# A change to a kernel

A Trainium2 kernel in raw Bass. Each change is traced through the code before it is run; then its result is given, and at the end why.

## The inputs

From the reference program:

~~~python
D_MODEL = 1024
BATCH = 1
SEQ = 256
DEPTH = 1
CHUNK = 64
EPS = 1e-6
GLA_HEADS = 4
GLA_DK = D_MODEL // 2
GLA_DV = D_MODEL
GLA_HK = GLA_DK // GLA_HEADS
GLA_HV = GLA_DV // GLA_HEADS
GLA_GATE_RANK = 16
GLA_GATE_NORMALIZER = 16.0
SSM_EXPAND = 2
SSM_DINNER = SSM_EXPAND * D_MODEL
SSM_HEADDIM = 64
SSM_HEADS = SSM_DINNER // SSM_HEADDIM
SSM_GROUPS = 8
SSM_HPG = SSM_HEADS // SSM_GROUPS
SSM_DSTATE = 128
SSM_CONV = 4
SSM_CONV_DIM = SSM_DINNER + 2 * SSM_GROUPS * SSM_DSTATE
MOE_GROUPS = 4
MOE_EPG = 8
MOE_EXPERTS = MOE_GROUPS * MOE_EPG
MOE_TOPK = 2
MOE_DFF = 256
N_BRANCH = 2
N_MOD = 6
IN_SIZES = (GLA_DK, GLA_DK, GLA_DV, GLA_DV, GLA_GATE_RANK, SSM_DINNER, SSM_CONV_DIM, SSM_HEADS, N_BRANCH * D_MODEL)
D_IN = GLA_DK + GLA_DK + GLA_DV + GLA_DV + GLA_GATE_RANK + SSM_DINNER + SSM_CONV_DIM + SSM_HEADS + N_BRANCH * D_MODEL
kernel_name = 'hybrid_gla_ssd_hmoe_adaln'
~~~

The reference program's inputs, by name, type and shape:

~~~text
x: float32 [1, 256, 1024]
c: float32 [1, 1024]
ada_w: float32 [1, 1024, 6144]
ada_b: float32 [1, 6144]
norm1_g: float32 [1, 1024]
w_in: float32 [1, 1024, 11312]
gla_w_gk2: float32 [1, 16, 512]
gla_b_gk: float32 [1, 512]
gla_norm_g: float32 [1, 256]
conv_w: float32 [1, 4, 4096]
conv_b: float32 [1, 4096]
dt_bias: float32 [1, 32]
a_log: float32 [1, 32]
d_skip: float32 [1, 32]
ssm_norm_g: float32 [1, 2048]
w_oa: float32 [1, 1024, 1024]
w_ob: float32 [1, 2048, 1024]
w_out: float32 [1, 1024, 1024]
norm2_g: float32 [1, 1024]
router_group_w: float32 [1, 1024, 4]
router_group_b: float32 [1, 4]
router_expert_w: float32 [1, 1024, 32]
router_expert_b: float32 [1, 32]
expert_w1: float32 [1, 4, 8, 1024, 256]
expert_w3: float32 [1, 4, 8, 1024, 256]
expert_w2: float32 [1, 4, 8, 256, 1024]
final_norm_g: float32 [1024]
~~~

## The kernel

This version passes the check below. Parts that the changes do not touch are left out, as marked.

~~~python
from contextlib import ExitStack
import concourse.bass as bass
import numpy as np
from concourse import mybir
F32, F32R, I32 = mybir.dt.float32, mybir.dt.float32r, mybir.dt.int32
ALU = mybir.AluOpType
ACT = mybir.ActivationFunctionType
AX_X = mybir.AxisListType.X
P = 128
T = 256
TT = T // P
D = 1024
KD = D // P
CH = 64
NC = T // CH
# ... lines 16 to 21 left out
CW, HC = 512, 256
# ... lines 23 to 25 left out
W = 64
MOE_SLOTS = 16
JOBS = 2 * T // W
LATE = 3
EARLY_E = E - LATE
ZERO_PARTS = 2 * T // P
FAR = 8 * T
OFF = {}
_at = 0
for _n, _w in (("q", 512), ("k", 512), ("v", 1024), ("g", 1024), ("gk", RANK), ("z", DI), ("xbc", CONV_CH),
               ("dt", SH), ("gate", 2 * D)):
# ... lines 37 to 39 left out
for _n, _w in (("conv_w", 128), ("conv_b", 32), ("ssm_g", 16), ("norm1", 8), ("norm2", 8), ("ada_b", 48), ("c", 8), ("gla_g", 2),
               ("rows", 3 * SH), ("ident", P), ("same", P), ("upto", P), ("after", P), ("earlier", P), ("upto1", CH),
               ("inch", 2 * P), ("count", W + 1), ("w_down", 8), ("tok", 2), ("part", 1)):
# ... lines 43 to 50 left out
BLOCKS = []
for _b in [("xbc", i) for i in range(8)] + [("k", 0), ("q", 0), ("v", 0), ("v", 1), ("g", 0), ("g", 1)]:
    BLOCKS += [_b] + ([("ada", ADA_AFTER[_b])] if _b in ADA_AFTER else [])
BLOCKS += [(_n, i) for _n in ("z", "gate") for i in range(4)]
BLOCKS += [(_n, i) for _n in ("oa", "ob", "out") for i in range(2)]
PIECES = []
for _n, _i in BLOCKS:
    for _h in range(2):
        PIECES += [(_n, _i, _h, r) for r in range(2 if _n == "ob" else 1)]
PIECE_AT = {p_: i for i, p_ in enumerate(PIECES)}
EARLY = [("ada", i, h, 0) for i in ADA_FIRST for h in range(2)]
# ... lines 62 to 70 stand in the diff
    PLAN += [("unit", "xbc", _i)] + ["small"] * (_i == 0)
    if 1 <= _i <= 6:
        PLAN += [("tr", _i - 1, 0), ("tr", _i - 1, 1)]
    if ("xbc", _i - 1) in ADA_AFTER:
        PLAN += [("adc", ADA_AFTER["xbc", _i - 1])]
    if ("xbc", _i) in ADA_AFTER:
        PLAN += [("ada", ADA_AFTER["xbc", _i])]
PLAN += [("unit", "k", 0), ("ada", 7), "acum", ("gklin", 0), ("gklin", 1)]
PLAN += [("unit", "q", 0), ("adc", 7), ("ada", 8), ("gsuf", 0), ("gsuf", 1), "gdec"]
for _i in range(2):
    PLAN += [("unit", "v", _i), ("adc", 8 + _i), ("ada", 9 + _i)] + [("arow", _i, j) for j in range(4)]
PLAN += [("cb", 0), ("cb", 1)]
for _i in range(2):
    PLAN += [("unit", "g", _i), ("adc", 10 + _i)] + [("ada", 11)] * (_i == 0) + [("gU", c, hp) for c in (2 * _i, 2 * _i + 1) for hp in range(2)]
for _i in range(5):
    PLAN += [("unit", "z", _i) if _i < 4 else ("unit", "gate", 0)]
    if _i == 0:
        PLAN += [("gO", t, hp) for t in range(TT) for hp in range(2)]
    else:
        PLAN += [(n, _i - 2, t) for n in ("off", "diag") for t in range(TT) if _i > 1] + [("U", _i - 1, c) for c in range(3)]
PLAN += [("unit", "gate", 1)] + [(n, 3, t) for n in ("off", "diag") for t in range(TT)] + [("oaT", i) for i in range(4)]
# ... lines 92 to 98 stand in the diff
RING_FREED = [(_i, _p) for _p in PIECES[-LOADS:] for _i in (
    [PIECE_AT[_p] % LOADS] + [LOADS + SPLIT_AT[_p] % HIGHS] * (_p in SPLITS[-HIGHS:]))]
PIECES_OF = {}
_at = 0
for _n in PLAN:
    if _n[0] == "unit":
        for _h in range(2):
            _at += 2 if _n[1] == "ob" else 1
            PIECES_OF[_n[1:], _h] = _at
    PIECES_OF[_n] = _at
def trunk(nc, x, final_norm_g, x_t, params, pieces, small_w, gk2_rows, router_w, expert_pieces, out):
    with ExitStack() as ctx:
        def sb(name, *dims):
            return ctx.enter_context(nc.sbuf_tensor(name, [P, *dims], F32))
        rounded = {}
        def sb2(name, *dims):
            with nc.sbuf_tensor(name, [P, *dims], F32) as plain:
                pass
            rounded[name] = ctx.enter_context(nc.sbuf_tensor(name + "_rounded", [P, *dims], F32R))
            return plain
        def sem(name):
            return ctx.enter_context(nc.semaphore(name))
        ring = sb2("ring", SLOTS, KD, HC)
        x_sb = sb2("x_sb", TT, D)
        hT = sb2("hT", KD, T)
        r_kq = sb("r_kq", 2048)
        r_k, r_q = r_kq[:, 0:1024], r_kq[:, 1024:2048]
        r_v = sb2("r_v", 2048)
        g_sb = sb2("g_sb", TT, D)
        r_z = sb2("r_z", 4096)
        r_xs = sb2("r_xs", 4096)
        r_bt = sb2("r_bt", 2048)
# ... lines 131 to 133 left out
        r_st = sb2("r_st", 4096)
        r_pv = sb2("r_pv", 3, 512)
        def view(region, pattern, **kw):
            return region[:].rearrange(pattern, **kw)
        k_tm = view(r_k, "p (t d) -> p t d", t=TT)
        qT = view(r_q, "p (h t) -> p h t", h=GH)
        v_tm = view(r_v, "p (t d) -> p t d", t=TT)
        z_tm = view(r_z, "p (t d) -> p t d", t=TT)
        xT = r_xs[:, 0:2048].rearrange("p (k t) -> p k t", k=KD)
        x_sqT = r_lm[:, 0:2048].rearrange("p (k t) -> p k t", k=KD)
        norm_m, norm_y, norm_s = (r_lm[:, 2048 + i * T:2048 + (i + 1) * T] for i in range(3))
        xs = view(r_xs, "p (t d) -> p t d", t=TT)
        BT = view(r_bt, "p (g t) -> p g t", g=SG)
        CT = view(r_ct, "p (g t) -> p g t", g=SG)
        Btm = view(r_btm, "p (t d) -> p t d", t=TT)
        u_cv = r_lm[:, 0:1024].rearrange("p (b a t) -> p b a t", b=2, a=2)
        acc_cv = r_lm[:, 1024:2048].rearrange("p (b a t) -> p b a t", b=2, a=2)
        xsT = r_lm[:, 2048:4096].rearrange("p (b a t) -> p b a t", b=2, a=4)
        M = view(r_lm, "p (t h s) -> p t h s", t=TT, h=SH)
# ... lines 153 to 159 stand in the diff
        xdt = view(r_v, "p (b t d) -> p b t d", b=2, t=TT)
        xdd = view(r_bt, "p (b t d) -> p b t d", b=2, t=TT)
        y_tmp = view(r_k, "p (b d) -> p b d", b=2)
        y_off = view(r_q, "p (b d) -> p b d", b=2)
        h_f = r_z[:, 0:2048].rearrange("p (k t) -> p k t", k=KD)
        as_k = lambda name: rounded[name][:].rearrange("p t d -> p (t d)").rearrange("p (k t) -> p k t", t=T)
        flat_k = lambda name: rounded[name][:].rearrange("p (k t) -> p k t", t=T)
# ... lines 167 to 174 stand in the diff
        gt2_two = r_q[:, 0:CW]
        diag = r_pv[:, 0:2, :]
        m_tmp = r_pv[:, 2, :]
        h2_parts = rounded["r_ct"][:].rearrange("p (t d) -> p t d", t=TT), rounded["r_v"][:].rearrange(
            "p (t d) -> p t d", t=TT)
        moe_slots = [r_z[:, 0:2048], r_z[:, 2048:4096], view(g_sb, "p t d -> p (t d)"), r_xs[:, 0:2048], r_xs[:, 2048:4096],
                     r_st[:, 2048:4096]] + [ring[:, i].rearrange("p k n -> p (k n)") for i, _ in RING_FREED] + [
                     r_bt[:], view(hT, "p k t -> p (k t)")]
        up_half = lambda s_: moe_slots[s_].rearrange("p (k n) -> p k n", k=KD)
        down_w = lambda s_: moe_slots[s_].rearrange("p (f d) -> p f d", f=2)
        fng = r_k[:, 0:D]
        sq_d = r_lm[:, 0:D]
        x2T = r_lm[:, D:D + KD * T].rearrange("p (k t) -> p k t", k=KD)
        sq_end = r_xs[:, 0:D]
        pickS = rounded["r_pv"][:, 0:2, :].rearrange("p b (t e r) -> p b t e r", t=TT, e=4)
        hsel = view(r_lm, "p (b k e r) -> p b k e r", b=2, k=KD, e=4)
# ... lines 191 to 193 left out
        y_row = r_st[:, 0:2 * CW].rearrange("p (b d) -> p b d", b=2)
        y_two = view(r_z, "p (t c d) -> p t c d", t=TT, c=2)
# ... lines 196 to 200 left out
        early_at = [view(r_v, "p d -> p d"), view(g_sb, "p t d -> p (t d)"), view(r_ct, "p d -> p d"), view(r_btm, "p d -> p d"),
                    view(r_bt, "p d -> p d"), r_st[:, 0:2048], r_xs[:, 2048:4096], view(r_kq, "p d -> p d")]
        early_at = [v.rearrange("p (k n) -> p k n", k=KD) for v in early_at]
        gkT, wgk2 = r_z[0:RANK + 1, 2688:2688 + T], r_z[0:RANK + 1, 2944:2944 + 512]
# ... lines 205 to 233 left out
        ident, same, upto, after, earlier, upto1, count, w_down = (
            par[:, PAR[n][0]:PAR[n][0] + PAR[n][1]] for n in "ident same upto after earlier upto1 count w_down".split())
# ... lines 236 to 253 left out
        hi_ok, lo_ok, half_read, ob_read, ada_read, h_full, h_hi, m_full, m_hi, ob_hi, oa_hi, h_lo = (
            sem(n) for n in ("hi_ok lo_ok half_read ob_read ada_read h_full h_hi m_full m_hi ob_hi oa_hi "
# ... lines 256 to 283 left out
        def mix_wait(eng, name):
            bank, b, turn = mix(name)
            eng.wait_ge(bank_full[b], turn + 1)
            return bank
        def mix_used(name):
            return bank_free[mix(name)[1]]
        def mix_taken(eng, name):
            _, b, turn = mix(name)
            eng.wait_ge(bank_free[b], turn + 1)
        def unit(name, half):
            n = 2 * UNITS.index(name) + half
            return ps[n % 4], n % 4, n // 4
        def unit_wait(eng, name, half):
            bank, b, turn = unit(name, half)
            eng.wait_ge(bank_full[b], turn + 1)
            return bank
        def unit_used(name, half):
            return bank_free[unit(name, half)[1]]
        def unit_taken(eng, name, half):
            _, b, turn = unit(name, half)
            eng.wait_ge(bank_free[b], turn + 1)
        def piece_used(eng, p_):
            kind, i, h, r = p_
            if kind == "ada":
                if h:
                    mix_wait(eng, ("ada", i))
                else:
                    eng.wait_ge(ada_read, ADA_ORDER.index(i) + 1)
            elif p_ in HALVES:
                eng.wait_ge(half_read, HALVES.index(p_) + 1)
            elif p_ in OB_FIRST:
                eng.wait_ge(ob_read, OB_FIRST.index(p_) + 1)
            else:
                unit_wait(eng, (kind, i), h)
# ... lines 318 to 344 left out
        def _(sp):
# ... lines 346 to 353 left out
            for n, p_ in list(enumerate(PIECES))[1:]:
# ... lines 355 to 361 left out
                if p_ == ("oa", 1, 1, 0):
                    unit_wait(sp, ("gate", 3), 1)
# ... lines 364 to 368 left out
            mix_wait(sp, ("obT", 7))
            load_moe(0)
            load_moe(1)
            for h in range(2):
                unit_wait(sp, ("oa", 1), h)
            load_moe(2)
            for h in range(2):
                unit_wait(sp, ("ob", 1), h)
# ... lines 377 to 384 left out
            for t in range(TT):
                unit_wait(sp, ("out", 1), t)
            load_moe(14)
            load_moe(15)
            for j in range(MOE_SLOTS, 3 * E):
                e, part = divmod(j - MOE_SLOTS, 3)
# ... lines 391 to 393 left out
                sp.wait_ge(down_full if part == 2 else up_full, e + 1)
# ... lines 395 to 406 left out
            for t in range(TT):
                for h in range(2):
                    sp.wait_ge(fin_done, 2 * t + h + 1)
                    sp.dma_start(out[0, t * P:(t + 1) * P, h * CW:(h + 1) * CW], x_sb[:, t, h * CW:(h + 1) * CW]).then_inc(
# ... lines 411 to 413 left out
        def _(pool):
            n = [0]
            def link(ins):
                n[0] += 1
                ins.then_inc(s_pool, 1)
                pool.wait_ge(s_pool, n[0])
            nc.gpsimd.memset(ones, 1.0).then_inc(s_ones, 1)
            link(nc.gpsimd.memset(zeros, 0.0))
            unit_wait(pool, ("xbc", 0), 1)
# ... lines 423 to 430 left out
            for j in range(4):
                b = j % 2
                if j == 0:
                    for name in [("gU", NC - 1, 0), ("gU", NC - 1, 1), ("cb", 0), ("cb", 1)]:
                        mix_wait(pool, name)
                if j >= 2:
                    for t in range(TT):
                        mix_wait(pool, ("diag", j - 2, t))
                    mix_wait(pool, ("U", j - 2, 2))
                src = xs[:, :, j * 512:(j + 1) * 512]
# ... lines 441 to 448 left out
            for e in range(EARLY_E):
                pool.wait_ge(idx_ok, e + 1)
                pool.wait_ge(y_out, e + 1)
                pool.indirect_dma_start(
                    out=y_rows[:, :], out_offset=bass.IndirectOffsetOnAxis(ap=idx_i[:, e:e + 1], axis=0), in_=y_row[:, e % 2],
                    in_offset=None, bounds_check=4 * T - 1, oob_is_err=False).then_inc(y_stored[e % 4], 16)
# ... lines 455 to 464 left out
        def _(act):
            n = [0]
            def link(ins):
                n[0] += 1
                ins.then_inc(s_act, 1)
                act.wait_ge(s_act, n[0])
            split = [0]
            def before(name):
                split_to(min(PIECES_OF[name] + AHEAD, len(SPLITS)))
            def split_to(count):
                while split[0] < count:
# ... lines 476 to 481 left out
                    nc.scalar.copy(high_of(p_), slot_of(p_)).then_inc(hi_ok, 1)
# ... lines 483 to 487 left out
            def ada_out(i):
                bank = mix_wait(act, ("ada", i))
                n_ = ADA_ORDER.index(i)
                if n_ >= 2:
                    mix_wait(act, ("adc", ADA_ORDER[n_ - 2]))
                nc.scalar.copy(ada_sum[:, n_ % 2], bank[:]).then_inc(mix_used(("ada", i)), 1)
            for n_ in range(2):
# ... lines 495 to 498 left out
                for i in (2 * n_, 2 * n_ + 1):
                    act.wait_ge(h_full, 2 * i + 2)
                    nc.scalar.copy(h_parts[0][:, 2 * i:2 * i + 2], h_f[:, 2 * i:2 * i + 2]).then_inc(h_hi, 1)
# ... lines 502 to 506 left out
            def conv_silu(g):
                act.wait_ge(conv_done, g + 1)
                if 4 <= g < 8:
                    mix_wait(act, ("tr", g // 2 - 2, 1))
                nc.scalar.activation(silu_out(g), acc_cv[:, g % 2], ACT.Silu).then_inc(silu_done, 1)
            for i in range(8):
                for half in range(2):
                    g = 2 * i + half
                    before((("xbc", i), half))
                    bank = unit_wait(act, ("xbc", i), half)
                    if g >= 2:
                        act.wait_ge(conv_done, g - 1)
                    if g == 0:
                        for a in range(2):
                            ins = nc.scalar.copy(u_cv[:, 0, a], first_unit[a])
                        ins.then_inc(unit_used(("xbc", 0), 0), 1)
                    else:
                        nc.scalar.copy(u_cv[:, g % 2].rearrange("p a t -> p (a t)"), bank[:]).then_inc(
# ... lines 525 to 533 left out
                if 1 <= i <= 6:
                    for t in range(TT):
                        before(("tr", i - 1, t))
                        bank = mix_wait(act, ("tr", i - 1, t))
                        dst = xs[:, t, (i - 1) * 512:i * 512] if i <= 4 else Btm[:, t, (i - 5) * 512:(i - 4) * 512]
                        nc.scalar.copy(dst, bank[:]).then_inc(mix_used(("tr", i - 1, t)), 1)
# ... lines 540 to 542 left out
            for t in range(TT):
                before((("k", 0), t))
                bank = unit_wait(act, ("k", 0), t)
                nc.scalar.copy(k_tm[:, t], bank[:]).then_inc(unit_used(("k", 0), t), 1)
# ... lines 547 to 556 left out
            for t in range(TT):
                before(("gsuf", t))
                bank = mix_wait(act, ("gsuf", t))
                if t:
                    act.wait_ge(kdec_done, t)
                nc.scalar.activation(gsuf_e, bank[:], ACT.Exp, scale=1.0 / 16).then_inc(mix_used(("gsuf", t)), 1)
            before("gdec")
            bank = mix_wait(act, "gdec")
            nc.scalar.activation(gdec[:].rearrange("p h c -> p (h c)"), bank[:, 0:GH * NC], ACT.Exp,
                                 scale=1.0 / 16).then_inc(mix_used("gdec"), 1)
            ada_out(8)
            for h in range(2):
                before((("q", 0), h))
                bank = unit_wait(act, ("q", 0), h)
                nc.scalar.mul(qT[:, 2 * h:2 * h + 2].rearrange("p h t -> p (h t)"), bank[:], HK ** -0.5).then_inc(
                    unit_used(("q", 0), h), 1)
            for i in range(2):
                for t in range(TT):
                    before((("v", i), t))
                    bank = unit_wait(act, ("v", i), t)
                    nc.scalar.copy(v_tm[:, t, i * CW:(i + 1) * CW], bank[:]).then_inc(unit_used(("v", i), t), 1)
                ada_out(9 + i)
                for j in range(4):
                    before(("arow", i, j))
                    mix_taken(act, ("arow", i, j))
                link(nc.scalar.activation(M[:, i], M[:, i], ACT.Abs))
                nc.scalar.activation(M[:, i], M[:, i], ACT.Exp, scale=-1.0).then_inc(L_done, 1)
            for i in range(2):
                for t in range(TT):
                    before((("g", i), t))
                    bank = unit_wait(act, ("g", i), t)
                    nc.scalar.activation(g_sb[:, t, i * CW:(i + 1) * CW], bank[:], ACT.Silu).then_inc(
                        unit_used(("g", i), t), 1)
                if i == 0:
                    ada_out(11)
            def gla_squares():
                for t in range(TT):
                    for hp in range(2):
                        before(("gO", t, hp))
                        bank = mix_wait(act, ("gO", t, hp))
# ... lines 597 to 612 left out
            for i in range(4):
                for t in range(TT):
                    before((("z", i), t))
                    bank = unit_wait(act, ("z", i), t)
                    nc.scalar.activation(z_tm[:, t, i * CW:(i + 1) * CW], bank[:], ACT.Silu).then_inc(
                        unit_used(("z", i), t), 1)
                if i == 0:
                    gla_squares()
                if i >= 3:
                    ssd_squares(i - 3)
            for i in range(4):
# ... lines 624 to 631 stand in the diff
                if i == 1:
                    for j in range(4):
                        before(("oaT", j))
                        bank = mix_wait(act, ("oaT", j))
                        for a in range(2):
                            m = 2 * j + a
                            ins = nc.scalar.mul(oa_parts[0][:, m], bank[:, a * T:(a + 1) * T],
                                                col("gla_g", m % 2))
                        ins.then_inc(oa_hi, 1)
            for i in range(8):
                before(("obT", i))
                bank = mix_wait(act, ("obT", i))
                for a in range(2):
# ... lines 645 to 654 stand in the diff
                    act.wait_ge(x2_done, 2 * i + t + 1)
                    if i or t:
                        act.wait_ge(x2_sq, 2 * i + t)
                    nc.scalar.activation(sq_d[:, 0:CW], x_sb[:, t, i * CW:(i + 1) * CW], ACT.Square,
                                         accum_out=st[:, 2 + 4 * i + t:3 + 4 * i + t]).then_inc(x2_sq, 1)
                for t in range(TT):
                    bank = mix_wait(act, ("x2T", i, t))
                    nc.scalar.copy(x2T[:, 4 * i:4 * i + 4, t * P:(t + 1) * P], bank[:].rearrange("p (k t) -> p k t", k=4)
                                   ).then_inc(mix_used(("x2T", i, t)), 1)
            act.wait_ge(rstd_ok, 1)
            for t in range(TT):
# ... lines 666 to 721 left out
        def _(dve):
            n = [0]
            def link(ins):
                n[0] += 1
                ins.then_inc(s_dve, 1)
                dve.wait_ge(s_dve, n[0])
# ... lines 728 to 740 left out
            def before(name):
                split_to(min(PIECES_OF[name] + AHEAD, len(SPLITS)))
            def split_to(count):
                while split[0] < count:
# ... lines 745 to 747 left out
                    nc.vector.tensor_tensor(low_of(p_), slot_of(p_), high_of(p_).bitcast(F32), ALU.subtract).then_inc(
                        lo_ok, 1)
            def modulation_out(i):
                if i >= 4:
                    before(("adc", i))
                bank = mix_wait(dve, ("adc", i))
                nc.vector.scalar_tensor_tensor(mod[:, 4 * i:4 * i + 4], bank[:, 0:4], 1.0 / 32, col("ada_b", 4 * i, 4), ALU.mult,
                                               ALU.add).then_inc(mix_used(("adc", i)), 1)
            nc.vector.memset(gkT, 1.0).then_inc(ones_done, 1)
            bank = mix_wait(dve, "sumsq")
            ins = nc.vector.tensor_scalar(norm_m, bank[:, 0:T], 1.0 / D, EPS, ALU.mult, ALU.add)
            ins.then_inc(mix_used("sumsq"), 1)
# ... lines 760 to 769 left out
            for n_ in range(2):
# ... lines 771 to 778 left out
                for k in range(4 * n_, 4 * n_ + 4):
                    nc.vector.tensor_scalar(h_f[:, k], xT[:, k], mod[:, 8 + k:9 + k], mod[:, k:k + 1], ALU.mult,
                                            ALU.add).then_inc(h_full, 1)
# ... lines 782 to 786 left out
            def small_out():
                before("small")
                bank = mix_wait(dve, "small")
                dve.wait_ge(ones_done, 1)
                nc.vector.tensor_copy(gkT[0:RANK, :], bank[0:RANK, 0:T])
                nc.vector.tensor_tensor(dt, bank[:, T:T + TT * SH].rearrange("p (t h) -> p t h", t=TT),
                                        rows[:, 0:1, :].to_broadcast([P, TT, SH]), ALU.add).then_inc(mix_used("small"), 1)
# ... lines 794 to 831 left out
            bank = mix_wait(dve, "acum")
            nc.vector.tensor_copy(acum, bank[:, 0:64].rearrange("p (t h) -> p t h", t=TT))
            nc.vector.tensor_copy(dend, bank[:, 64:128].rearrange("p (t h) -> p t h", t=TT))
            nc.vector.tensor_copy(cdec[:].rearrange("p c h -> p (c h)"), bank[:, 128:256]).then_inc(mix_used("acum"), 1)
# ... lines 836 to 838 left out
            for t in range(TT):
                before(("gklin", t))
                bank = mix_wait(dve, ("gklin", t))
                nc.vector.tensor_copy(gk_ls[:, t], bank[:]).then_inc(mix_used(("gklin", t)), 1)
# ... lines 843 to 853 left out
            for t in range(TT):
                if t:
                    for j in range(4):
                        mix_wait(dve, ("arow", t - 1, j))
# ... lines 858 to 864 left out
                for j in range(4):
                    before(("arow", t, j))
                    bank = mix_wait(dve, ("arow", t, j))
                    ins = nc.vector.tensor_tensor(M[:, t, 8 * j:8 * j + 8], bank[:].rearrange("p (h s) -> p h s", s=CH),
                                                  over(acum[:, t, 8 * j:8 * j + 8], CH), ALU.subtract)
                    ins.then_inc(mix_used(("arow", t, j)), 1)
            for t in range(TT):
                before(("cb", t))
                bank = mix_wait(dve, ("cb", t))
# ... lines 874 to 876 left out
                nc.vector.tensor_tensor(Mt, Mt, cb, ALU.mult).then_inc(mix_used(("cb", t)), 1)
            modulation_out(10)
            mix_taken(dve, "gdec")
            for c_ in range(NC):
                if c_ == 2:
                    modulation_out(11)
                for hp in range(2):
                    before(("gU", c_, hp))
                    bank = mix_wait(dve, ("gU", c_, hp))
# ... lines 886 to 895 left out
                    ins.then_inc(mix_used(("gU", c_, hp)), 1)
# ... lines 897 to 903 left out
            for t in range(TT):
                for hp in range(2):
                    bank = mix_wait(dve, ("gO", t, hp))
# ... lines 907 to 911 left out
                    ins.then_inc(mix_used(("gO", t, hp)), 1)
            def ssd_states(j):
                hs = slice(8 * j, 8 * j + 8)
                for c_ in range(3):
                    before(("U", j, c_))
                    bank = mix_wait(dve, ("U", j, c_))
# ... lines 918 to 923 left out
                    ins.then_inc(mix_used(("U", j, c_)), 1)
                    mix_taken(dve, ("U", j, c_))
            def ssd_outputs(j):
                hs = slice(8 * j, 8 * j + 8)
                dve.wait_ge(skip_done, 2 * j + 2)
                for t in range(TT):
                    lo = CH if t == 0 else 0
                    before(("off", j, t))
                    off = mix_wait(dve, ("off", j, t))
                    nc.vector.tensor_tensor(heads(y_off[lo:, t]), heads(off[lo:, :]), over(eacum[lo:, t, hs], SP_),
                                            ALU.mult).then_inc(mix_used(("off", j, t)), 1)
                for t in range(TT):
                    lo = CH if t == 0 else 0
                    before(("diag", j, t))
                    dg = mix_wait(dve, ("diag", j, t))
                    nc.vector.tensor_tensor(y_tmp[:, t], dg[:], xs[:, t, j * 512:(j + 1) * 512], ALU.add).then_inc(
# ... lines 940 to 953 left out
            for i in range(4):
                before(("oaT", i))
                mix_wait(dve, ("oaT", 3))
                bank, _, _ = mix(("oaT", i))
                dve.wait_ge(oa_hi, i + 1)
                for a in range(2):
                    m = 2 * i + a
                    ins = nc.vector.scalar_tensor_tensor(oa_parts[1][:, m], bank[:, a * T:(a + 1) * T],
                                                         col("gla_g", m % 2), oa_parts[0][:, m].bitcast(F32), ALU.mult, ALU.subtract)
                ins.then_inc(mix_used(("oaT", i)), 1)
            for i in range(4, 12):
                mix_taken(dve, ("adc", i))
            link(nc.vector.scalar_tensor_tensor(mod[:, 32:40], mod[:, 32:40], 1.0, col("norm2", 0, 8), ALU.add, ALU.mult))
            def modulation_rows(w):
# ... lines 968 to 972 left out
                for h in range(2):
                    before(("gtb", w, h))
                    bank = mix_wait(dve, ("gtb", w, h))
                    half = slice(h * W, (h + 1) * W)
                    if w == 1:
                        ins = nc.vector.tensor_copy(gt2_two[half], bank[half, :])
                    else:
                        ins = nc.vector.tensor_copy(gt1b[:, h * 512:(h + 1) * 512], bank[:])
                    ins.then_inc(mix_used(("gtb", w, h)), 1)
# ... lines 982 to 990 left out
            for i in range(8):
                before(("obT", i))
                bank = mix_wait(dve, ("obT", i))
                dve.wait_ge(ob_hi, i + 1)
                for a in range(2):
                    m = 2 * i + a
                    ins = nc.vector.scalar_tensor_tensor(ob_parts[1][:, m], bank[:, a * T:(a + 1) * T],
                                                         col("ssm_g", m), ob_parts[0][:, m].bitcast(F32), ALU.mult, ALU.subtract)
                ins.then_inc(mix_used(("obT", i)), 1)
            for i in range(4):
# ... lines 1001 to 1026 stand in the diff
            link(nc.vector.reduce_sum(wsum, wrs.rearrange("p k n -> p n k"), AX_X))
            nc.vector.tensor_tensor(wrs, wr, over(mod[:, 32:40], 36), ALU.mult).then_inc(wrs_ok, 1)
            dve.wait_ge(s_x, 16)
            for i in range(2):
                for t in range(TT):
                    before((("out", i), t))
                    bank = unit_wait(dve, ("out", i), t)
                    xs_ = x_sb[:, t, i * CW:(i + 1) * CW]
                    link(nc.vector.tensor_tensor(m_tmp, bank[:], gt1b[:, i * CW:(i + 1) * CW], ALU.mult))
                    ins = nc.vector.tensor_tensor(xs_, xs_, m_tmp, ALU.add)
                    ins.then_inc(x2_done, 1)
                    dve.wait_ge(x2_done, 2 * i + t + 1)
                if i == 0:
                    bank = mix_wait(dve, "shift")
                    nc.vector.tensor_tensor(rb, rb, bank[:, 0:36], ALU.add).then_inc(mix_used("shift"), 1)
                    mix_taken(dve, "shift")
            dve.wait_ge(x2_sq, 2 * TT)
            link(nc.vector.tensor_tensor(st[:, 2:4], st[:, 2:4], st[:, 6:8], ALU.add))
            rstd(st[:, 2:4], D)
            nc.vector.tensor_copy(st[:, 8:10], st[:, 2:4]).then_inc(rstd_ok, 1)
            for t in range(TT):
                bank = mix_wait(dve, ("router", t))
                nc.vector.scalar_tensor_tensor(lg[:, t], bank[:, 0:36], st[:, 2 + t:3 + t], rb, ALU.mult, ALU.add
                                               ).then_inc(mix_used(("router", t)), 1)
            for t in range(TT):
                mix_taken(dve, ("router", t))
            def low_part(t):
                dve.wait_ge(h2_hi, t + 1)
                nc.vector.scalar_tensor_tensor(h2_parts[1][:, t], x_sb[:, t], st[:, 2 + t:3 + t], h2_parts[0][:, t].bitcast(F32),
                                               ALU.mult, ALU.subtract).then_inc(h2_lo, 1)
# ... lines 1057 to 1061 left out
            def pick(dst, vals, top_):
# ... lines 1063 to 1065 left out
                link(nc.vector.tensor_tensor(dst, tmp, over(top, EG), ALU.is_equal))
            link(nc.vector.reduce_max(top1, lge, AX_X))
            pick(first, lge, top1)
            link(nc.vector.scalar_tensor_tensor(rest, first, -1e30, lge, ALU.mult, ALU.add))
            link(nc.vector.reduce_max(top2, rest, AX_X))
            pick(second, rest, top2)
            link(nc.vector.tensor_tensor(rest, first, second, ALU.add))
# ... lines 1073 to 1094 left out
            bank = mix_wait(dve, "pos")
# ... lines 1096 to 1107 left out
            for m in range(4):
                dve.wait_ge(sel_full, m + 1)
                k = 2 * m + 1
                nc.vector.tensor_scalar(hsel[:, 0, k].rearrange("p e r -> p (e r)"), ps[4 + m][:, 4 * W:8 * W],
                                        mod[:, 32 + k:33 + k], mod[:, 24 + k:25 + k], ALU.mult, ALU.add).then_inc(sel_taken2, 1)
# ... lines 1113 to 1153 left out
            def output_rows(m, e):
                nc.vector.tensor_scalar(idx_i[:, m:m + 1], ps[e % 2][:, 3 * P + m:3 * P + m + 1], -1.0, col("part"), ALU.mult,
                                        ALU.add).then_inc(idx_ok, 1)
# ... lines 1157 to 1208 left out
            with dve.If(extra > 0):
                with dve.Fori(1, extra + 1) as j:
# ... lines 1211 to 1229 left out
                    for t in range(TT):
                        for h in range(2):
                            half = x_sb[:, t, h * CW:(h + 1) * CW]
# ... lines 1233 to 1250 left out
            for t in range(TT):
                if t:
                    add_gathered(t)
                for h in range(2):
                    dve.wait_ge(late_sum, LATE + t)
                    half = x_sb[:, t, h * CW:(h + 1) * CW]
                    nc.vector.tensor_tensor(half, half, ps[4 + 2 * t + h][:], ALU.add).then_inc(y_sum, 1)
            dve.wait_ge(s_fng, 16)
            dve.wait_ge(x3_sq, 2 * TT)
            link(nc.vector.tensor_tensor(st[:, 4:6], st[:, 10:12], st[:, 12:14], ALU.add))
            rstd(st[:, 4:4 + TT], D)
            for t in range(TT):
                for h in range(2):
                    half = slice(h * CW, (h + 1) * CW)
                    nc.vector.scalar_tensor_tensor(x_sb[:, t, half], x_sb[:, t, half], st[:, 4 + t:5 + t], fng[:, half], ALU.mult,
                                                   ALU.mult).then_inc(fin_done, 1)
        @block.tensor
        def _(pe):
# ... lines 1269 to 1280 left out
            def modulation(i, *then_keep):
                bank = begin(("ada", i))
                for h in range(2):
                    p_ = ("ada", i, h, 0)
                    loaded(pe, p_)
                    for k in range(KD):
                        j = k % 4 * 32
                        ins = mm(bank[j:j + 32, h * HC:(h + 1) * HC], c_wide[:, k], slot_of(p_)[:, k], k < 4, k >= 4)
                    ins.then_inc(full(("ada", i)) if h else ada_read, 1)
                    keep_clock(then_keep[h] if then_keep else 0)
            def modulation_columns(i):
                mix_taken(pe, ("ada", i))
# ... lines 1293 to 1296 left out
            def split_product(o, l, r, start, stop):
                for n_, (a_, b_) in enumerate(((0, 0), (0, 1), (1, 0))):
                    ins = mm(o, l[a_], r[b_], start and n_ == 0, stop and n_ == 2)
                return ins
            def parts(p_):
                pe.wait_ge(lo_ok, SPLIT_AT[p_] + 1)
                return high_of(p_), low_of(p_)
            def bank_of(u, half):
                bank, b, turn = unit(u, half)
                if turn:
# ... lines 1307 to 1313 stand in the diff
                        continue
# ... lines 1315 to 1329 stand in the diff
                    for k in range(KD // 2):
                        if a == 0 and k % 2 == 0:
                            pe.wait_ge(h_lo, k // 2 + 1)
                        split_product(first_unit[a], [v[:, k, a * P:(a + 1) * P] for v in w],
                                      [v[:, k] for v in h_parts], k == 0, False)
            def second_half_of_first_unit():
                w = parts(PIECES[0])
                for a in range(2):
                    for k in range(KD // 2, KD):
                        if a == 0 and k % 2 == 0:
                            pe.wait_ge(h_lo, k // 2 + 1)
                        ins = split_product(first_unit[a], [v[:, k, a * P:(a + 1) * P] for v in w],
# ... lines 1342 to 1365 stand in the diff
                            pe.wait_ge(x2_done, t + 1)
                            transposed(("x2T", 0, t), [x_sb[:, t, k * P:(k + 1) * P] for k in range(4)])
            def project(u, src=h_parts):
                (token_major if u[0] in TOKEN_MAJOR else channel_major)(u, src)
            def transposed(name, pieces, rows=P):
                bank = begin(name)
                at = 0
                for src in pieces:
                    ins = nc.tensor.transpose(bank[:, at:at + P], src, ident)
                    at += P
                ins.then_inc(full(name), 1)
            pe.wait_ge(s_ones, 1)
            keep_clock(WARM)
            bank = begin("sumsq")
            for k in range(KD):
                pe.wait_ge(x_sq, k // 4 + 1)
                ins = mm(bank[:, 0:T], ones, x_sqT[:, k], k == 0, k == KD - 1)
# ... lines 1383 to 1396 left out
            for i in range(8):
                project(("xbc", i))
                if i == 0:
                    pe.wait_ge(s_small, 32)
                    bank = begin("small")
                    for k in range(KD):
                        mm(bank[0:RANK, 0:T], wsm[:, k, 0:RANK], h_f[:, k], k == 0, k == KD - 1)
                    for t in range(TT):
                        for k in range(KD):
                            ins = mm(bank[:, T + t * SH:T + (t + 1) * SH], h_f[:, k, t * P:(t + 1) * P], wsm[:, k, RANK:], k == 0,
                                     k == KD - 1)
                    ins.then_inc(full("small"), 1)
                if 1 <= i <= 6:
                    pe.wait_ge(s_const, 16)
                    pe.wait_ge(silu_done, 2 * i)
                    src = xsT[:, (i - 1) % 2] if i <= 4 else BT[:, 4 * (i - 5):4 * (i - 4)]
                    for t in range(TT):
                        transposed(("tr", i - 1, t), [src[:, m, t * P:(t + 1) * P] for m in range(4)])
# ... lines 1415 to 1455 left out
            for t in range(TT):
                bank = begin(("cb", t))
                for g in range(SG):
                    for a in range(2):
                        cs = slice(t * P + a * CH, t * P + (a + 1) * CH)
# ... lines 1461 to 1497 left out
            def ssd_outputs(j):
# ... lines 1499 to 1508 left out
                for t in range(TT):
                    mix_taken(pe, ("cb", t))
                    bank = begin(("diag", j, t))
                    for h in range(8):
                        for b in range(2):
                            part = slice(b * CH, (b + 1) * CH)
# ... lines 1515 to 1597 left out
            def up(halves, bank, rows_, done):
# ... lines 1599 to 1601 left out
                ins.then_inc(done, 1)
            def down(w2, hidden_, bank, done):
# ... lines 1604 to 1607 left out
                ins.then_inc(done, 1)
# ... lines 1609 to 1674 left out
            def scatter(e, t):
# ... lines 1676 to 1679 left out
                for h in range(2):
                    part = slice(h * W, (h + 1) * W)
# ... lines 1682 to 1702 left out
            with pe.If(extra > 0):
                with pe.Fori(1, extra + 1) as j:
# ... lines 1705 to 1719 left out
                    for t in range(TT):
                        for h in range(2):
                            part = slice(h * W, (h + 1) * W)
                            ins = mm(ps[4 + 2 * t + h][:], x_turnW[part, t], y_row[part, 0])
# ... lines 1724 to 1736 left out
            scatter(E - 2, 1)
            down_of(E - 1)
            keep_clock(3, ps[0])
            for t in range(TT):
                scatter(E - 1, t)
def by_partition(w):
    return np.ascontiguousarray(w.reshape(-1, P, w.shape[-1]).transpose(1, 0, 2))
def packed(inputs):
    w_in = inputs["w_in"][0]
    of = {"ada": inputs["ada_w"][0], "oa": inputs["w_oa"][0], "ob": inputs["w_ob"][0], "out": inputs["w_out"][0]}
# ... lines 1747 to 1753 stand in the diff
            pieces[n] = by_partition(w[r * D:(r + 1) * D, at:at + HC])
    small = np.concatenate([w_in[:, OFF["gk"]:OFF["gk"] + RANK], w_in[:, OFF["dt"]:OFF["dt"] + SH]], axis=1)
    experts = np.empty((3 * E, P, KD * HC), np.float32)
    for e in range(E):
        g, i = divmod(e, EG)
        w1, w3, w2 = (by_partition(inputs[n][0, g, i]) for n in ("expert_w1", "expert_w3", "expert_w2"))
        for h in range(2):
            fs = slice(h * P, (h + 1) * P)
            experts[3 * e + h] = np.concatenate([w1[:, :, fs], w3[:, :, fs]], axis=2).reshape(P, -1)
        experts[3 * e + 2] = w2.reshape(P, -1)
    col = {n: inputs[n_][0].reshape(-1, P).T for n, n_ in (("conv_w", "conv_w"), ("conv_b", "conv_b"), ("ssm_g", "ssm_norm_g"),
# ... lines 1765 to 1768 left out
    p_, n_ = np.arange(P)[:, None], np.arange(P)[None]
    chunk = p_ // CH == n_ // CH
    const = {"ident": p_ == n_, "same": chunk, "upto": chunk & (p_ <= n_), "after": chunk & (p_ > n_), "earlier": p_ < n_,
# ... lines 1772 to 1774 left out
             "tok": FAR - 4 * (p_ + P * np.arange(TT)[None]), "part": FAR + p_ // W}
# ... lines 1776 to 1780 left out
    return {"x": inputs["x"], "final_norm_g": inputs["final_norm_g"], "x_t": by_partition(inputs["x"][0].T), "params": params,
            "pieces": pieces, "small_w": by_partition(small),
            "gk2_rows": np.concatenate([inputs["gla_w_gk2"][0], inputs["gla_b_gk"]], axis=0),
            "router_w": np.concatenate([by_partition(router).reshape(P, -1), router_b], axis=1), "expert_pieces": experts}
def kernel(**inputs):
# ... lines 1786 to 1791 left out
    for name, a in laid_out.items():
        arrays[f"in_{name}"] = a
        args.append(nc.dram_tensor(f"in_{name}", a.shape, mybir.dt.from_np(a.dtype), kind="ExternalInput").ap())
    out = nc.dram_tensor("out", inputs["x"].shape, F32, kind="ExternalOutput").ap()
# ... lines 1796 to 1798 left out
~~~

## The check

Each version is built for the chip and then run in the instruction-level simulator with its race detector on. The run must end, and the outputs must be finite and agree with the reference within bounds. A version can fail by a data race, a semaphore race, a deadlock, NaN or inf, wrong values, a read of memory that it has not written, or a refusal by the build. The simulator fills memory that was never written with NaN and refuses most reads of bytes that still belong to an earlier tile.

## Change 1, to the kernel above

~~~diff
--- before.py
+++ after.py
@@ -62,9 +62,9 @@
 SPLITS = [p_ for p_ in PIECES if p_[0] != "ada"]
 SPLIT_AT = {p_: i for i, p_ in enumerate(SPLITS)}
 UNITS = [b_ for b_ in BLOCKS if b_[0] != "ada"]
-TOKEN_MAJOR = ("k", "v", "g", "z", "out")
+TOKEN_MAJOR = ("k", "v", "g", "z", "gate", "oa", "out")
 HALVES = [p_ for p_ in SPLITS if p_[0] in TOKEN_MAJOR and p_[2] == 0]
-OB_FIRST = [p_ for p_ in SPLITS if p_[0] == "ob" and p_[3] == 0]
+OB_FIRST = [p_ for p_ in SPLITS if p_[0] == "ob" and p_[2:] != (1, 1)]
 PLAN = ["sumsq"]
 PLAN += [(n, b) for b in ADA_FIRST for n in ("ada", "adc")]
 for _i in range(8):
@@ -92,7 +92,7 @@
 for _i in range(2):
     PLAN += [("unit", "gate", 2 + _i)] + [("gtb", _i, h) for h in range(2)]
 PLAN += [("unit", "oa", 0)] + [("obT", i) for i in range(8)] + [("unit", "oa", 1)]
-PLAN += [("unit", n, i) for n in ("ob", "out") for i in range(2)]
+PLAN += [("unit", "ob", 0), ("unit", "ob", 1)] + [("mT", i, t) for i in range(2) for t in range(TT)] + [("unit", "out", 0), ("unit", "out", 1)]
 PLAN += ["shift"] + [("x2T", 0, t) for t in range(TT)] + [("router", t) for t in range(TT)] + [("x2T", 1, t) for t in range(TT)] + ["pos"]
 MIX = [n for n in PLAN if n[0] != "unit"]
 MIX_AT = {n: i for i, n in enumerate(MIX)}
@@ -153,7 +153,7 @@
         rhsL = r_st[:, 0:2048].rearrange("p (h s) -> p h s", h=SH)
         gla_st = view(r_st, "p (c h v) -> p c h v", c=NC, h=GH)
         zeros = r_pv[:].rearrange("p a b -> p (a b)")[:, 0:D]
-        gateT = view(r_st, "p (m t) -> p m t", m=2 * KD)
+        gate_tm = view(r_st, "p (t d) -> p t d", t=TT)
         gk_abs = r_pv[:, 0, :]
         gk_sp = r_pv[:, 1, :]
         gsuf_e = r_pv[:, 2, :]
@@ -167,8 +167,8 @@
         h_parts = rounded["hT"][:], as_k("x_sb")
         oa_parts = flat_k("r_btm"), as_k("g_sb")
         ob_parts = flat_k("r_lm"), flat_k("r_xs")
-        mT = view(r_bt, "p (m t) -> p m t", m=KD)
-        m_parts = rounded["hT"][:], flat_k("r_bt")
+        m_tm = view(r_bt, "p (t d) -> p t d", t=TT)
+        m_parts = rounded["hT"][:], flat_k("r_v")
         ada_sum = r_st[:, 3072:4096].rearrange("p (b n) -> p b n", b=2)
         c_wide = r_st[:, 2048:2048 + KD * 32].rearrange("p (k n) -> p k n", k=KD)
         gt1b = view(r_k, "p d -> p d")
@@ -624,8 +624,7 @@
                 for h in range(2):
                     before((("gate", i), h))
                     bank = unit_wait(act, ("gate", i), h)
-                    m = 4 * i + 2 * h
-                    nc.scalar.activation(gateT[:, m:m + 2].rearrange("p m t -> p (m t)"), bank[:], ACT.Sigmoid).then_inc(
+                    nc.scalar.activation(gate_tm[:, h, i * CW:(i + 1) * CW], bank[:], ACT.Sigmoid).then_inc(
                         unit_used(("gate", i), h), 1)
                 if i < 3:
                     ssd_squares(i + 1)
@@ -645,10 +644,12 @@
                     m = 2 * i + a
                     ins = nc.scalar.mul(ob_parts[0][:, m], bank[:, a * T:(a + 1) * T], col("ssm_g", m))
                 ins.then_inc(ob_hi, 1)
-            for i in range(4):
-                before((("ob", i // 2), i % 2))
-                act.wait_ge(m_full, i + 1)
-                nc.scalar.copy(m_parts[0][:, 2 * i:2 * i + 2], mT[:, 2 * i:2 * i + 2]).then_inc(m_hi, 1)
+            for i in range(2):
+                for t in range(TT):
+                    before((("ob", i), 1))
+                    bank = mix_wait(act, ("mT", i, t))
+                    nc.scalar.copy(m_parts[0][:, 4 * i:4 * i + 4, t * P:(t + 1) * P], bank[:].rearrange("p (m n) -> p m n", m=4)
+                                   ).then_inc(m_hi, 1)
             before(PLAN[-1])
             for i in range(2):
                 for t in range(TT):
@@ -1001,26 +1002,30 @@
                 for h in range(2):
                     before((("gate", i), h))
                     unit_taken(dve, ("gate", i), h)
-            for name in ("oa", "ob"):
-                for i in range(2):
-                    for h in range(2):
-                        before(((name, i), h))
-                        bank = unit_wait(dve, (name, i), h)
-                        m = 4 * i + 2 * h
-                        dst = mT[:, m:m + 2].rearrange("p m t -> p (m t)")
-                        if name == "oa":
-                            ins = nc.vector.tensor_tensor(dst, bank[:], gateT[:, m:m + 2].rearrange("p m t -> p (m t)"),
-                                                          ALU.mult)
-                        else:
-                            link(nc.vector.tensor_tensor(m_tmp, bank[:], gateT[:, KD + m:KD + m + 2].rearrange(
-                                "p m t -> p (m t)"), ALU.mult))
-                            nc.vector.tensor_tensor(dst, dst, m_tmp, ALU.add).then_inc(m_full, 1)
-                            dve.wait_ge(m_hi, m // 2 + 1)
-                            ins = nc.vector.tensor_tensor(
-                                m_parts[1][:, m:m + 2].rearrange("p m t -> p (m t)"), dst,
-                                m_parts[0][:, m:m + 2].bitcast(F32).rearrange("p m t -> p (m t)"), ALU.subtract)
-                        ins.then_inc(unit_used((name, i), h), 1)
-                        unit_taken(dve, (name, i), h)
+            for i in range(2):
+                for t in range(TT):
+                    before((("oa", i), t))
+                    bank = unit_wait(dve, ("oa", i), t)
+                    cs = slice(i * CW, (i + 1) * CW)
+                    nc.vector.tensor_tensor(m_tm[:, t, cs], bank[:], gate_tm[:, t, cs], ALU.mult).then_inc(
+                        unit_used(("oa", i), t), 1)
+                    unit_taken(dve, ("oa", i), t)
+            for i in range(2):
+                for t in range(TT):
+                    before((("ob", i), t))
+                    bank = unit_wait(dve, ("ob", i), t)
+                    cs = slice(i * CW, (i + 1) * CW)
+                    nc.vector.tensor_tensor(m_tmp, bank[:], gate_tm[:, t, D + i * CW:D + (i + 1) * CW], ALU.mult).then_inc(
+                        unit_used(("ob", i), t), 1)
+                    unit_taken(dve, ("ob", i), t)
+                    nc.vector.tensor_tensor(m_tm[:, t, cs], m_tm[:, t, cs], m_tmp, ALU.add).then_inc(m_full, 1)
+                    dve.wait_ge(m_full, 2 * i + t + 1)
+                for t in range(TT):
+                    bank = mix_wait(dve, ("mT", i, t))
+                    dve.wait_ge(m_hi, 2 * i + t + 1)
+                    part = (slice(None), slice(4 * i, 4 * i + 4), slice(t * P, (t + 1) * P))
+                    nc.vector.tensor_tensor(m_parts[1][part], bank[:].rearrange("p (m n) -> p m n", m=4),
+                                            m_parts[0][part].bitcast(F32), ALU.subtract).then_inc(mix_used(("mT", i, t)), 1)
             dve.wait_ge(s_wr, 16)
             shift_w = wr.rearrange("p k n -> p n k")
             link(nc.vector.tensor_tensor(wrs, wr, over(mod[:, 24:32], 36), ALU.mult))
@@ -1307,7 +1312,6 @@
                     pe.wait_ge(bank_free[b], turn)
                 return bank, bank_full[b]
             def channel_major(u, src):
-                n_r = 2 if u[0] == "ob" else 1
                 for half in range(2):
                     if u == ("xbc", 0) and half == 0:
                         second_half_of_first_unit()
@@ -1315,15 +1319,12 @@
                     if u == ("xbc", 1) and half == 0:
                         unit_taken(pe, ("xbc", 0), 0)
                     bank, done = bank_of(u, half)
+                    w = parts((*u, half, 0))
                     for a in range(2):
-                        for r in range(n_r):
-                            w = parts((*u, half, r))
-                            for k in range(KD):
-                                ins = split_product(bank[:, a * T:(a + 1) * T], [v[:, k, a * P:(a + 1) * P] for v in w],
-                                                    [v[:, r * KD + k] for v in src], r == 0 and k == 0,
-                                                    r == n_r - 1 and k == KD - 1)
-                            if a == 1:
-                                ins.then_inc(done if r == n_r - 1 else ob_read, 1)
+                        for k in range(KD):
+                            ins = split_product(bank[:, a * T:(a + 1) * T], [v[:, k, a * P:(a + 1) * P] for v in w],
+                                                [v[:, k] for v in src], k == 0, k == KD - 1)
+                    ins.then_inc(done, 1)
             def first_half_of_first_unit():
                 w = parts(PIECES[0])
                 for a in range(2):
@@ -1342,24 +1343,33 @@
                                             [v[:, k] for v in h_parts], False, k == KD - 1)
                 _, done = bank_of(("xbc", 0), 0)
                 ins.then_inc(done, 1)
-            def merged(k):
-                unit_taken(pe, ("ob", k // 4), k // 2 % 2)
+            def merged_turned(i, t):
+                pe.wait_ge(m_full, 2 * i + t + 1)
+                transposed(("mT", i, t), [m_tm[:, t, m * P:(m + 1) * P] for m in range(4 * i, 4 * i + 4)])
             def token_major(u, src):
-                for half in range(2):
-                    w = [v.rearrange("p a b -> p (a b)").rearrange("p (k n) -> p k n", n=CW) for v in parts((*u, half, 0))]
+                pieces_ = [(*u, h, r) for h in range(2) for r in range(2 if u[0] == "ob" else 1)]
+                for n_p, p_ in enumerate(pieces_):
+                    w = [v.rearrange("p a b -> p (a b)").rearrange("p (k n) -> p k n", n=CW) for v in parts(p_)]
+                    last = n_p == len(pieces_) - 1
                     for t in range(TT):
                         bank, done = bank_of(u, t)
+                        if u == ("out", 0):
+                            mix_taken(pe, ("mT", n_p, t))
                         for kh in range(KD // 2):
-                            k = half * KD // 2 + kh
-                            if u == ("out", 0) and t == 0 and k % 2 == 0:
-                                merged(k)
+                            k = n_p * KD // 2 + kh
                             ins = split_product(bank[:], [v[:, k, t * P:(t + 1) * P] for v in src], [v[:, kh] for v in w],
-                                                k == 0, k == KD - 1)
-                        if half:
+                                                k == 0, last and kh == KD // 2 - 1)
+                        if last:
                             ins.then_inc(done, 1)
                         elif t:
-                            ins.then_inc(half_read, 1)
-                    if u == ("out", 1) and half == 0:
+                            ins.then_inc(ob_read if u[0] == "ob" else half_read, 1)
+                        if u == ("out", 0) and n_p == 0 and t == 0:
+                            for tt in range(TT):
+                                merged_turned(1, tt)
+                    if u == ("ob", 1) and n_p == 0:
+                        for t in range(TT):
+                            merged_turned(0, t)
+                    if u == ("out", 1) and n_p == 0:
                         pe.wait_ge(wrs_ok, 1)
                         mm(begin("shift")[:, 0:36], ones, wsum).then_inc(full("shift"), 1)
                         for t in range(TT):
@@ -1747,7 +1757,10 @@
     pieces = np.empty((len(EARLY) + len(PIECES), P, KD, HC), np.float32)
     for n, (kind, i, h, r) in enumerate(EARLY + PIECES):
         w, at = (of[kind], 0) if kind in of else (w_in, OFF[kind])
-        if kind in TOKEN_MAJOR:
+        if kind == "ob":
+            rows_ = slice((2 * h + r) * D // 2, (2 * h + r + 1) * D // 2)
+            pieces[n] = by_partition(w[rows_, i * CW:(i + 1) * CW]).reshape(P, KD, HC)
+        elif kind in TOKEN_MAJOR:
             pieces[n] = by_partition(w[h * D // 2:(h + 1) * D // 2, at + i * CW:at + (i + 1) * CW]).reshape(P, KD, HC)
         else:
             at += i * CW + h * HC
~~~

### Trace

**Step 1. The diff, hunk by hunk.**
- `TOKEN_MAJOR` gains "gate" and "oa", not "ob". `HALVES` grows by 4 gate and 2 oa entries. `OB_FIRST` becomes three pieces per ob unit, six in all.
- `PLAN` puts four `("mT", i, t)` names between unit ob 1 and unit out 0, so `MIX` has four more bank turns.
- `gateT` becomes `gate_tm` over the same `r_st`. `mT` becomes `m_tm` over the same `r_bt`. `m_parts[1]` moves from `r_bt` to `r_v`.
- ACT writes the sigmoid to `gate_tm`, then copies the mT banks into `m_parts[0]`, incrementing `m_hi`.
- DVE forms `m_tm` token by token, increments `m_full`, then subtracts from the mT banks into `m_parts[1]`.
- `channel_major` loses `n_r`, the r loop and the `ob_read` increment.
- `merged` becomes `merged_turned`. `token_major` takes four pieces for "ob", increments `ob_read`, and issues the transposes.
- `packed` lays ob out as 512 rows by 512 columns per piece.

**Step 2. Semaphore counts for gate and oa.**
`HALVES` lists the h = 0 piece of each token-major unit in `SPLITS` order. `token_major` gives one `half_read` per unit, at n_p = 0 and t = 1. For ("gate", 0) the pieces are (h 0, r 0) and (h 1, r 0): n_p = 0 gives `half_read`, and n_p = 1 gives `done` at each t. ("out", 1) behaves the same way. The counts agree, and the h = 1 piece falls to `unit_wait(eng, (kind, i), h)` with h = 1, the bank finished last.

**Step 3. Gate layout in `r_st`.**
`gate_tm[:, 1, 0:512]` is columns 2048 to 2559, which gate 0 did not write before. `c_wide` sits at 2048 to 2303 and `ada_sum` at 3072 to 4095. Could ACT overwrite them too soon? Their last printed PE readers are ada 11 and adc 11, planned with the g units. ACT runs `gla_squares` during z 0, and its `mix_wait(act, ("gO", t, hp))` needs a later PE matmul. The Trainium skill says matmuls start and complete in program order, so a completed gO matmul covers both readers. Gate 0 comes after z 3 on ACT. No printed fault here.

**Step 4. Layout of ob weights.**
Piece (h, r) holds rows (2h + r)·512 to (2h + r + 1)·512. `by_partition` gives [128, 4, 512], reshaped to [128, 8, 256], and `token_major` reads it back as k by 512. With n_p = 2h + r, k = 4·n_p + kh runs from 0 to 15, matching the 16 blocks of `ob_parts`. The layout suits `token_major`.

**Step 5. Which function runs for ob?**
The dispatcher is outside the diff:
`(token_major if u[0] in TOKEN_MAJOR else channel_major)(u, src)`.
The new tuple is `("k", "v", "g", "z", "gate", "oa", "out")`. For u = ("ob", 0), `u[0] in TOKEN_MAJOR` is false, so `channel_major` runs. The call site is in left-out lines the diff does not change. Could it name `token_major` directly? In the passing version that would read only pieces r = 0 and never increment `ob_read`, on which `piece_used` waits; the two-piece ob code was in `channel_major`. So the call reaches `channel_major` through `project` or directly.

**Step 6. The ob units as the machine runs them.**
For ("ob", 0), half 0, PE takes `parts(("ob", 0, 0, 0))` and multiplies k = 0 to 7 for a = 0 and 1, then increments `done`. Half 1 takes ("ob", 0, 1, 0). Pieces with r = 1 are never read. Only 8 of 16 contraction blocks are summed, and the weights have the other layout, so the numbers would be wrong. `ob_read` is incremented solely in `ins.then_inc(ob_read if u[0] == "ob" else half_read, 1)` inside `token_major`, under `u[0] == "ob"`. It stays 0.

**Step 7. The transposes of the first half.**
`merged_turned(0, t)` is called only under `if u == ("ob", 1) and n_p == 0:` in `token_major`, which never sees ob. Thus ("mT", 0, 0) and ("mT", 0, 1) are never begun.
- ACT, i = 0, t = 0: `bank = mix_wait(act, ("mT", i, t))` waits for `bank_full[b] >= turn + 1`.
- DVE, if it gets past the two ob 0 banks, waits for the same value. It makes `m_full` 1 and 2 first, but no PE instruction is reached that uses them.
- PE, if it gets past ob 1, enters ("out", 0), n_p = 0, t = 0, and meets `mix_taken(pe, ("mT", n_p, t))`, which needs `bank_free[b] >= turn + 1`.

Could another turn of the bank supply the missing increment? The next mix work on PE is `merged_turned(1, tt)`, placed after the t = 0 products of out 0 and behind that `mix_taken`. "shift" comes later still. The DVE increment of `bank_free` itself follows DVE's `mix_wait`. The wait is closed on itself: PE needs DVE, DVE needs a transpose that PE lacks.

**Step 8. Does the ring stop sooner?**
`piece_used` for ("ob", 0, 0, 0) is `eng.wait_ge(ob_read, 1)`, which cannot pass. Any load or split that reuses that slot stops there. `LOADS`, `HIGHS` and their wait lines are left out, so which engine stops first is not settled. If PE's ob 1 pieces are held back this way, PE stops in `parts` on `lo_ok`. Both routes end in the same state.

**Step 9. Remaining places.**
New operands are legal as printed: the transposes read fp32 `m_tm` from SBUF; the DVE subtraction has one PSUM input. The mT order in PE code, if reached, would be (0,0), (0,1), (1,0), (1,1), then shift, matching `PLAN`. `m_parts[1]` over `r_v` is written only after the impossible mT wait, so a conflict with `xdt` readers cannot arise. `m_tm` is written by DVE in the bytes that `mT` used, and the `unit_used` and `unit_taken` pairs remain. `before((("ob", i), 0))` covers two ob pieces plus `AHEAD`, whose value is not shown; this matters only for a `token_major` ob.

**Step 10. Weighing.**
The wrong partial sums of step 6 never reach an output, because the run cannot end. The missing mT transposes and the absent `ob_read` increments hold on every schedule. No earlier race or refusal shows in the printed lines. The forecast is a hang in the ob and out stretch, with PE, ACT and DVE waiting on increments that nothing issues.

Verdict before the run: it deadlocks (chance of passing: 4 in 100).

### Result

The version deadlocked.

~~~text
DeadlockException: Deadlock detected!
simulate(): machine quiescent with 44 timeline(s) still parked — deadlock:
  core 0 I-1199: parked on SemWait { wait: SyncWait { sync_type: semaphore, id: 136, ant_name: Some("ob_read"), wait_mode: sem_ge_imm, wait_value: Some(1), wait_reg: None }, receive_overhead_ns: 8 }
  core 0 I-201: parked on SemWait { wait: SyncWait { sync_type: semaphore, id: 136, ant_name: Some("ob_read"), wait_mode: sem_ge_imm, wait_value: Some(1), wait_reg: None }, receive_overhead_ns: 0 }
  core 0 I-2341: parked on SemWait { wait: SyncWait { sync_type: semaphore, id: 133, ant_name: Some("hi_ok"), wait_mode: sem_ge_imm, wait_value: Some(52), wait_reg: None }, receive_overhead_ns: 7 }
  core 0 I-550: parked on SemWait { wait: SyncWait { sync_type: semaphore, id: 194, ant_name: Some("idx_ok"), wait_mode: sem_ge_imm, wait_value: Some(1), wait_reg: None }, receive_overhead_ns: 8 }
  core 0 I-5792: parked on SemWait { wait: SyncWait { sync_type: semaphore, id: 134, ant_name: Some("lo_ok"), wait_mode: sem_ge_imm, wait_value: Some(53), wait_reg: None }, receive_overhead_ns: 29 }
[cut]
~~~

## Trying a fix

Step 6 found it: ob runs in channel_major, so ob_read stays 0. I-1199 and I-201 wait for ob_read 1; the waits for hi_ok 52 and lo_ok 53 follow. The message is cut. TOKEN_MAJOR needs "ob", HALVES must exclude it, and DVE must split all four pieces first.

~~~diff
--- before.py
+++ after.py
@@ -63,6 +63,6 @@
 SPLIT_AT = {p_: i for i, p_ in enumerate(SPLITS)}
 UNITS = [b_ for b_ in BLOCKS if b_[0] != "ada"]
-TOKEN_MAJOR = ("k", "v", "g", "z", "gate", "oa", "out")
-HALVES = [p_ for p_ in SPLITS if p_[0] in TOKEN_MAJOR and p_[2] == 0]
+TOKEN_MAJOR = ("k", "v", "g", "z", "gate", "oa", "ob", "out")
+HALVES = [p_ for p_ in SPLITS if p_[0] in TOKEN_MAJOR and p_[0] != "ob" and p_[2] == 0]
 OB_FIRST = [p_ for p_ in SPLITS if p_[0] == "ob" and p_[2:] != (1, 1)]
 PLAN = ["sumsq"]
@@ -1013,5 +1013,5 @@
             for i in range(2):
                 for t in range(TT):
-                    before((("ob", i), t))
+                    before((("ob", i), 1))
                     bank = unit_wait(dve, ("ob", i), t)
                     cs = slice(i * CW, (i + 1) * CW)
~~~

With ob in token_major, six ob_read increments match OB_FIRST, every ob piece is read, and the mT transposes are issued. HALVES keeps its old entries. DVE's earlier split target equals the one it already used at t = 1, so both banks can finish whatever AHEAD is, down to 1. The remaining risks are the left-out ob call site, an AHEAD too large for the three-piece reuse, and waits on reused regions that the deadlock hid. Chance of passing: 72 in 100.

The patched version passed the check.

The run confirms that ob in `token_major` cures the fault; the patched version was not run on a chip. The DVE hunk was not tested alone and is not proven. DVE must split all four pieces before it waits for the first ob bank, but the hunk is needed for that only if `AHEAD`, left out, is below 2; otherwise `before(((("ob", i), t))` at t = 0 already covers them, and the hunk only moves up splits due at t = 1. No part of the change is given up.

## Why change 1 failed

The deciding rule comes from the code and the message: a wait whose increment no issued instruction makes never ends. Before the change `channel_major` served ob and itself incremented `ob_read` on its r = 0 pieces, so dispatch and increment agreed. A chip would hang too; the Trainium skill's page on debugging hangs names unsatisfiable semaphore waits as a usual cause.

The trace in hindsight. The forecast was right. Steps 5 and 6 decided it. Step 8 left open which wait stops first, and the result settles it for PE: it stands at `lo_ok` 53, the first piece of ob 1, so the mT cycle of step 7, stated with "if it gets past ob 1", was not reached. Its missing transposes are real in the code. The partial sums of step 6 were issued for ob 0, but no output came of them. The patched version has neither, since ob now goes through `token_major`. Step 8 rested on left-out lines for slot reuse. Step 9 noted that `before((("ob", i), 0))` depends on `AHEAD`.

To carry over. When a kind of work moves from one routine to another, check that the dispatch condition really sends it there, and that every increment removed from the old routine that a remaining wait still counts on is issued on the path taken.
